# Multi-layer network with convolution, recurrence, state-space mixing, MLP and attention

A Trainium2 kernel in Tile, and a series of changes to it. Each change is traced through the code, then its result is given.

The kernel keeps the activations `h` as eight [128, 512] SBUF tiles, features on partitions and time along the free dimension. Weights stream through `prep` and `get_w`, are split into a rounded `hi` and a remainder `lo`, and `mm3` accumulates three float32r products per contraction block into a PSUM bank. The `even` layer runs a gated 31-tap convolution, pooled gates and a normalised output product; later layers run a linear recurrence, a state-space block, MLPs and banded attention with sinks. Buffers are tagged tiles with a fixed number of slots, freed at their last reader. Tracked dependencies order the engines, while `self.after()` and priorities steer the order of issue.

## The inputs

The reference program's inputs, by name, type and shape:

~~~text
x: float32 [1, 512, 1024]
norm_even: float32 [1, 1024]
w_in_even: float32 [1, 1024, 5120]
conv_a_w: float32 [1, 31, 1024]
conv_a_b: float32 [1, 1024]
ln_a_g: float32 [1, 1024]
ln_a_b: float32 [1, 1024]
pool_w: float32 [1, 4, 256, 256]
pool_b: float32 [1, 4, 256]
pool_scale: float32 [1, 1024]
w_out_even: float32 [1, 2048, 1024]
norm_odd: float32 [1, 1024]
w_in_odd: float32 [1, 1024, 3072]
conv_c_w: float32 [1, 4, 1536]
conv_c_b: float32 [1, 1536]
w_rg: float32 [1, 12, 128, 128]
b_rg: float32 [1, 1536]
w_ig: float32 [1, 12, 128, 128]
b_ig: float32 [1, 1536]
lru_lambda: float32 [1, 1536]
w_out_odd: float32 [1, 1536, 1024]
final_norm: float32 [1024]
p_2: float32 [2, 1, 512, 256]
norm_mix_2: float32 [2, 1024]
ssm_lambda_re_2: float32 [1, 64, 64]
ssm_lambda_im_2: float32 [1, 64, 64]
ssm_log_dt_2: float32 [1, 64]
ssm_b_re_2: float32 [1, 64, 64, 16]
ssm_b_im_2: float32 [1, 64, 64, 16]
ssm_c_re_2: float32 [1, 64, 16, 64]
ssm_c_im_2: float32 [1, 64, 16, 64]
ssm_d_2: float32 [1, 1024]
ssm_w_glu_2: float32 [1, 1024, 2048]
kv_norm_2: float32 [1024]
w_k_2: float32 [1024, 256]
w_v_2: float32 [1024, 256]
w_q_2: float32 [1, 1024, 1024]
attn_sinks_2: float32 [1, 16]
w_o_2: float32 [1, 1024, 1024]
norm_mlp_2: float32 [2, 1024]
w_up_2: float32 [2, 1024, 4096]
w_down_2: float32 [2, 4096, 1024]
norm_ple_2: float32 [2, 1024]
w_ple_gate_2: float32 [2, 1024, 1024]
w_ple_proj_2: float32 [2, 256, 1024]
norm_final_2: float32 [1024]
~~~

## The kernel

This version passes the check below. Parts that the changes do not touch are left out, as marked.

~~~python
from contextlib import ExitStack, contextmanager, nullcontext
import numpy as np
import concourse.bass as bass
import concourse.tile as tile
from concourse import mybir
F32 = mybir.dt.float32
F32R = mybir.dt.float32r
I32 = mybir.dt.int32
BF16 = mybir.dt.bfloat16
AF = mybir.ActivationFunctionType
ALU = mybir.AluOpType
PSUM = bass.MemoryType.PSUM
T = 512
D = 1024
KC = 31
def pack_w(w):
    k, n = w.shape
    return np.ascontiguousarray(w.reshape(k // 128, 128, n // 128, 128).transpose(2, 1, 0, 3)).reshape(n // 128, 128, k)
def group_w(w):
    n, p, k = w.shape
    c = 1024 // k
    return np.ascontiguousarray(w.reshape(n // c, c, p, k).transpose(0, 2, 1, 3)).reshape(n // c, p, 1024)
def cols(v):
    return np.ascontiguousarray(v.reshape(-1, 128).T)
class Vecs:
    def __init__(self):
        self.parts, self.at, self.n = [], {}, 0
    def add(self, name, a):
        self.at[name] = (self.n, a.shape[1])
        self.parts.append(a)
        self.n += a.shape[1]
    def array(self):
        return np.ascontiguousarray(np.concatenate(self.parts, axis=1))
PF = np.arange(1024).reshape(8, 8, 16).transpose(0, 2, 1).reshape(-1)
PT = np.arange(512).reshape(64, 8).T.reshape(-1)
QH = np.array([[(2 * kp) * 4 + i, (2 * kp + 1) * 4 + i] for kp in range(2) for i in range(4)]).reshape(-1)
QP = (QH[:, None] * 64 + np.arange(64)[None]).reshape(-1)
def gcols(v):
    return cols(v[PF])
def pair_n(a):
    r = a.reshape((32, 2, 64) + a.shape[2:])
    r = np.moveaxis(r, 0, 2)
    return np.ascontiguousarray(r).reshape((128, 32) + a.shape[2:])
def host_layout(i):
    f = {}
    f["xT"] = np.ascontiguousarray(i["x"][0].T[PF]).reshape(8, 128, T)
    f["w_in_even"] = pack_w(i["w_in_even"][0][PF])
    f["pool_w"] = group_w(np.stack([pack_w(i["pool_w"][0, g]) for g in range(4)]).reshape(8, 128, 256))
    f["w_out_even"] = pack_w(i["w_out_even"][0][:, PF])
    f["w_in_odd"] = pack_w(i["w_in_odd"][0][PF])
    f["w_rig"] = np.stack([i["w_rg"][0], i["w_ig"][0]], axis=2).reshape(12, 128, 256)
    f["w_out_odd"] = pack_w(i["w_out_odd"][0][:, PF])
    f["pT"] = np.stack([i["p_2"][0, 0][PT].T.reshape(2, 128, T), i["p_2"][1, 0].T.reshape(2, 128, T)])
    f["w_proj"] = np.stack([group_w(pack_w(i["w_ple_proj_2"][l][:, PF])) for l in range(2)])
    f["w_gate"] = np.stack([pack_w(i["w_ple_gate_2"][l][PF][:, PF]) for l in range(2)])
    f["w_up"] = np.stack([pack_w(i["w_up_2"][l][PF]) for l in range(2)])
    f["w_down"] = np.stack([pack_w(i["w_down_2"][l][:, PF]) for l in range(2)])
    g = i["ssm_w_glu_2"][0][PF]
    f["w_glu"] = pack_w(np.concatenate([g[:, :1024][:, PF], g[:, 1024:][:, PF]], axis=1))
    f["w_k"] = pack_w(i["w_k_2"][PF])
    f["w_v"] = np.ascontiguousarray(i["w_v_2"][PF].reshape(2, 4, 128, 256).transpose(0, 2, 1, 3)).reshape(2, 128, 1024)
    f["w_q"] = pack_w(i["w_q_2"][0][PF][:, QP])
    f["w_o"] = np.stack([group_w(pack_w(i["w_o_2"][0][QP[:512]][:, PF])), group_w(pack_w(i["w_o_2"][0][QP[512:]][:, PF]))])
    b = lambda n: pair_n(i[n][0]).reshape(128, 8, 64).transpose(1, 0, 2)
    c = lambda n: pair_n(i[n][0].transpose(0, 2, 1)).reshape(128, 8, 64).transpose(1, 0, 2)
    g = lambda a: np.repeat(a.reshape(32, 2, 1, 16), 64, axis=2).reshape(8, 4, 128, 16).transpose(0, 2, 1, 3).reshape(8, 128, 64)
    f["bc"] = np.ascontiguousarray(np.concatenate([b("ssm_b_re_2"), b("ssm_b_im_2"), c("ssm_c_re_2"), c("ssm_c_im_2"),
                                                   g(i["final_norm"]), g(i["norm_mix_2"][0])], axis=2))
    v = Vecs()
    v.add("g_even", gcols(i["norm_even"][0]))
    v.add("conv_a_w", np.ascontiguousarray(i["conv_a_w"][0].reshape(KC, 8, 128).transpose(2, 1, 0)).reshape(128, 8 * KC))
    v.add("conv_a_b", cols(i["conv_a_b"][0]))
    v.add("ln_g", cols(i["ln_a_g"][0]))
# ... lines 74 to 76 left out
    v.add("g_odd", gcols(i["norm_odd"][0]))
    v.add("conv_c_w", np.ascontiguousarray(i["conv_c_w"][0].reshape(4, 12, 128).transpose(2, 1, 0)).reshape(128, 48))
    v.add("conv_c_b", cols(i["conv_c_b"][0]))
    v.add("b_rg", cols(i["b_rg"][0]))
    v.add("b_ig", cols(i["b_ig"][0]))
    v.add("lam", cols(i["lru_lambda"][0]))
    v.add("log_dt", np.repeat(i["ssm_log_dt_2"][0].reshape(32, 2).T, 64, axis=0))
    v.add("lam_re", pair_n(i["ssm_lambda_re_2"][0]))
    v.add("lam_im", pair_n(i["ssm_lambda_im_2"][0]))
# ... lines 86 to 94 left out
    v.add("g_fin2", gcols(i["norm_final_2"]))
    v.add("sinks", np.repeat(i["attn_sinks_2"][0][QH].reshape(1, 16), 128, axis=0))
    f["vecs"] = v.array()
    c = Vecs()
    c.add("ident", np.eye(128, dtype=np.float32))
    fix = np.zeros((128, 30), np.float32)
    o = 0
    for w in (2, 4, 8, 16):
        fix[:, o:o + w] = w / np.minimum(np.arange(1, w + 1), w).astype(np.float32)
        o += w
    c.add("fix", fix)
    c.add("eye16", np.tile(np.eye(16, dtype=np.float32), (8, 1)))
    c.add("chunk", np.repeat(np.arange(64, dtype=np.float32)[None], 128, axis=0))
    c.add("half", np.repeat(np.repeat(np.eye(2, dtype=np.float32)[::-1], 64, axis=0), 16, axis=1))
    c.add("not0", np.repeat((np.arange(64) > 0).astype(np.float32)[None], 128, axis=0))
    f["consts"] = c.array()
    inv = np.float32(500000.0) ** (-np.arange(0, 16, 2, dtype=np.float32) / np.float32(16))
    ang = np.arange(T, dtype=np.float32)[None, :] * inv[:, None].astype(np.float32)
    cs, sn = np.cos(ang, dtype=np.float32), np.sin(ang, dtype=np.float32)
    ct, st = np.ones((2, 64, T), np.float32), np.zeros((2, 64, T), np.float32)
    ct[:, 0:8], ct[:, 8:16], st[:, 0:8], st[:, 8:16] = cs, cs, -sn, sn
    f["rope"] = np.stack([ct.reshape(128, T), st.reshape(128, T)])
    qi = np.arange(128)[:, None] + 128
    kj = np.arange(256)[None, :]
    band = (kj <= qi) & (qi - kj < 128)
    mask = np.where(band, 0.0, -1e30).astype(np.float32)
    first = np.where(kj <= qi - 128, 0.0, -1e30).astype(np.float32)
    f["mask"] = np.concatenate([mask, first], axis=1)
    return f, v.at, c.at
class Kern:
    LOOK = 3
    X0, X1, WARM, EARLY, EAGER = 0, (0, 1), 24, 0, 2
    SMALLP, BN = 3000, 0
    NACT, CACT = range(8), range(0, 8, 2)
    LNC, LNS = (6, 3), (7, 2)
    YA, LNP, SQB, TS = 3, 2, 3, (8, 0, 0)
    SQX, EPOS = (0, 2, 5), (0, 4)
    BOOST = 400
    on_pool = frozenset(range(107))
    def __init__(self, ctx, tc, I, O, vat, cat):
        self.tc, self.nc, self.I, self.O = tc, tc.nc, I, O
        self.vat, self.cat = vat, cat
        P = lambda name, bufs, **k: ctx.enter_context(tc.tile_pool(name=name, bufs=bufs, **k))
# ... lines 138 to 148 left out
    def uid(self):
        Kern._uid += 1
        return Kern._uid
    @contextmanager
    def phase(self, sq=("sq", 2), accs=1, **banks):
        u = self.uid()
        with self.tc.tile_pool(name=f"ps{u}", bufs=1, space=PSUM, reuse_waits="tile") as self.ps:
            with self.tc.tile_pool(name=f"l{u}", bufs=1, reuse_waits="tile") as self.p_l:
                self.banks, self.sq, self.accs = banks, sq, accs
                yield
    def H(self, name="h"):
        return self.p_h.tile([128, T], F32, tag="h", name=name)
    p_m = None
    def L(self, tag, bufs=1, dt=F32, shape=(128, T)):
        p = self.p_m if self.p_m and tag in ("acc", "sq", "rs") else self.p_l
        return p.tile(list(shape), dt, tag=tag, name=tag, bufs=bufs)
    def X(self):
        return [self.p_xg.tile([128, T], F32R, tag="xg", name="xg") for _ in range(2)]
    def LR(self, tag, bufs):
        return [self.L(tag, bufs, F32R) for _ in range(2)]
    def bank(self, tag="mm"):
        if tag == "st":
            return self.ps_st.tile([128, T], F32, tag="st", name="st")
        return self.ps.tile([128, T], F32, tag=tag, name=tag, bufs=self.banks[tag])
    def V(self, name, j=0, n=1):
        o, w = self.vat[name]
        return self.vecs[:, o + j:o + j + n]
    def act(self, out, in_, func, scale=1.0, bias=0.0):
        self.nc.scalar.activation(out=out, in_=in_, func=func, scale=scale, bias=bias)
    def tt(self, out, a, b, op, eng=None):
        (eng or self.nc.vector).tensor_tensor(out=out, in0=a, in1=b, op=op)
    def mul(self, out, a, b, eng=None):
        self.tt(out, a, b, ALU.mult, eng)
    def add(self, out, a, b, eng=None):
        self.tt(out, a, b, ALU.add, eng)
    def sub(self, out, a, b, eng=None):
        self.tt(out, a, b, ALU.subtract, eng)
    def stt(self, out, a, s, b, op0, op1):
        self.nc.vector.scalar_tensor_tensor(out=out, in0=a, scalar=s, in1=b, op0=op0, op1=op1)
    def ts(self, out, a, s1, op0, s2=None, op1=None, eng=None):
        (eng or self.nc.vector).tensor_scalar(out=out, in0=a, scalar1=s1, scalar2=s2, op0=op0, **({} if op1 is None else {"op1": op1}))
    def after(self, engine=mybir.EngineType.PE):
        return self.tc.issue_after([i for i in self.nc.cur_bb.bb.instructions if i.engine == engine][-1])
    def later(self, n):
        return self.tc.high_priority(offset=-n)
    def queue_w(self, ap, kt, tag=None):
        self.chunks.append((ap, kt, tag))
    def prep(self, n, tags=None):
# ... lines 197 to 201 left out
        with self.tc.high_priority(offset=self.BOOST if n > 3 else 0):
            raw = self.p_raw.tile([128, 1024], F32, tag="raw", name="raw")
            nc.sync.dma_start(out=raw[:, :w], in_=ap)
            hi = self.L(*tags[0], F32R, (128, m)) if tags else self.p_hi.tile([128, 1024], F32R, tag="hi", name="hi")
            self.act(hi[:, :w], raw[:, :w], AF.Copy)
            lo = self.L(*tags[1], F32R, (128, m)) if tags else self.p_lo.tile([128, 1024], F32R, tag="lo", name="lo")
            self.sub(lo[:, :w], raw[:, :w], hi.bitcast(F32)[:, :w], nc.gpsimd if n in self.on_pool else None)
        self.prepped[n] = (hi, lo)
    def get_w(self):
        n = self.next_get
        self.next_get += 1
        while self.next_prep <= min(n + self.LOOK, len(self.chunks) - 1, self.hold - 1):
            self.prep(self.next_prep)
            self.next_prep += 1
        return self.prepped.pop(n)
    def mm3(self, out, w, wk, x, start, stop):
        hi, lo = w
        xh, xl = x
        sl = slice(wk * 128, wk * 128 + 128)
        mm = self.nc.tensor.matmul
        mm(out, hi[:, sl], xh, start=start, stop=False)
        mm(out, hi[:, sl], xl, start=False, stop=False)
        mm(out, lo[:, sl], xh, start=False, stop=stop)
    def split(self, x, tiles, g=None):
        hi, lo = tiles
        if g is None:
            self.act(hi, x, AF.Copy)
            self.sub(lo, x, hi.bitcast(F32))
        else:
            self.act(hi, x, AF.Copy, scale=g)
            self.stt(lo, x, g, hi.bitcast(F32), ALU.mult, ALU.subtract)
        return hi, lo
    def mtile(self, xs, tag="mm", o=None):
        o = self.bank(tag) if o is None else o
        w = self.get_w()
        for k, x in enumerate(xs):
            self.mm3(o, w, k, x, k == 0, k == len(xs) - 1)
        return o
# ... lines 240 to 253 left out
    def sums(self, hs, w):
        n = w.shape[-1]
        st = self.bank("st")
        for k, h in enumerate(hs):
            q = self.p_xg.tile([128, T], F32, tag="xg", name="sq")
            self.act(q, h, AF.Square)
            for b in range(4):
                self.nc.tensor.matmul(st[:, b * n:b * n + n], q[:, b * 128:b * 128 + 128], w[:, k], start=k + b == 0, stop=k == 7 and b == 3)
        return st[:, 0:4 * n]
    def columns(self, acc, st, o):
        with self.tc.high_priority(offset=1500):
            for b in range(4):
                self.nc.tensor.matmul(st[:, o + b:o + b + 1], acc[:, b * 128:b * 128 + 128], self.ones[:, 0:1], start=True, stop=True)
    def rsqrt_col(self, v):
        w = v.shape[-1]
        s = self.p_s.tile([128, 16], F32, tag="rs", name="rs_s")
        y, e = s[:, 0:w], s[:, w:2 * w]
        with self.tc.high_priority(offset=1500):
            self.ts(y.bitcast(I32), v.bitcast(I32), -0.5, ALU.mult, float(0x5F3759DF), ALU.add)
            for _ in range(3):
                self.stt(e, y, -0.5, y, ALU.mult, ALU.mult)
                self.mul(e, e, v)
                self.stt(y, e, 1.5, y, ALU.add, ALU.mult)
        return y
    def rms_col(self, acc, eps=1e-6, tag="st"):
        st = self.bank(tag)
        self.columns(acc, st, 0)
        v = self.p_s.tile([128, 4], F32, tag="v", name="v_s")
        with self.tc.high_priority(offset=1500):
            self.ts(v, st[:, 0:4], 1.0 / D, ALU.mult, eps, ALU.add)
        return self.rsqrt_col(v)
    def spread_bank(self, d, tag="st"):
        with self.tc.high_priority(offset=1500):
            bc = self.bank(tag)
            for b in range(4):
                self.nc.tensor.matmul(bc[:, 128 * b:128 * b + 128], d[:, b:b + 1].to_broadcast([128, 128]), self.ident, start=True, stop=True)
        return bc
    def spread(self, d, bufs=1, tag="st"):
        out = self.L("rs", bufs)
        self.act(out, self.spread_bank(d, tag), AF.Copy)
        return out
    def rstd(self, hs, tag="st"):
        return self.spread(self.rms_col(self.square_sum(hs), tag=tag), tag=tag)
    def consts(self):
        nc = self.nc
        self.vecs = self.p_const.tile([128, self.I["vecs"].shape[1]], F32, name="vecs")
        nc.sync.dma_start(out=self.vecs, in_=self.I["vecs"])
        ct = self.p_const.tile([128, self.I["consts"].shape[1]], F32, name="ctile")
        nc.scalar.dma_start(out=ct, in_=self.I["consts"])
        C = lambda n: ct[:, self.cat[n][0]:self.cat[n][0] + self.cat[n][1]]
        self.ident, self.fix, self.eye16, self.chunk, self.not0 = (C(n) for n in ("ident", "fix", "eye16", "chunk", "not0"))
        self.half = C("half")
        self.halfpi = self.p_const.tile([128, 1], F32, name="halfpi")
        nc.gpsimd.memset(self.halfpi, 1.5707963267948966)
        self.ones = self.p_const.tile([128, 128], F32, name="ones")
        nc.vector.memset(self.ones, 1.0)
        o = self.bank("st")
        for _ in range(self.WARM):
            nc.tensor.matmul(o[:, 0:128], self.ones, self.ones, start=True, stop=True)
        warm = self.p_const.tile([128, 1], F32, name="warm")
        self.act(warm, self.halfpi, AF.Silu)
        self.tab, self.U, self.acc12 = [], [], []
    def load_x(self, ps=None):
        h = []
        for k in range(8):
            if ps is not None and k == self.X0:
                ps += self.proj_in(1, "big", 16)
            t = self.H("h")
            self.nc.sync.dma_start(out=t, in_=self.I["xT"][k])
            h.append(t)
            for _ in range(self.X1.count(k)):
                self.prep(self.next_prep)
                self.next_prep += 1
        return h
    def even(self, h, behind_norm, extra, tables):
        nc = self.nc
        hw = self.L("hw", 1, F32, (128, 8 * KC))
        self.ts(hw, self.V("conv_a_w", 0, 8 * KC), 0.5, ALU.mult)
        xu, acc = [], None
        for k in range(8):
# ... lines 334 to 336 left out
            else:
                self.act(q, h[k], AF.Square)
            xu.append(self.split(h[k], self.LR("big", 16), self.V("g_even", k)))
            if k == 0:
                acc = q
# ... lines 342 to 349 left out
        def more(i, ks):
            for k in ks:
                with self.after():
                    self.mm3(first[i], ws[i], k, xu[k], k == 0, k == 7)
        ws += [self.get_w() for _ in range(2)]
        more(2, range(self.EPOS[0]))
        st = self.bank("st")
        with self.after():
            self.columns(acc, st, 0)
        v = self.p_s.tile([128, 4], F32, tag="v", name="v_s")
# ... lines 360 to 366 left out
        more(2, range(self.EPOS[0], self.EPOS[1]))
        with self.after():
            rb = self.spread_bank(rc)
        rs = self.L("rs")
        with self.tc.high_priority(offset=1500):
            self.act(rs, rb, AF.Copy)
        more(2, range(self.EPOS[1], 8))
        more(3, range(8))
        xg = []
        for k in range(8):
            n = self.L("pl", 3)
            self.stt(n, h[k], self.V("g_even", k), rs, ALU.mult, ALU.mult)
            xg.append(self.split(n, self.X()))
        us = []
        for c in range(8):
            th = self.L("th", 2)
            u = self.L("b", 9)
            if c < self.EAGER:
                pv, pg = first[2 * c:2 * c + 2]
                self.mul(th, pg, rs)
                pg = th
                self.mul(u, pv, rs)
                pv = u
            else:
                pv = self.mtile(xg)
                pg = self.mtile(xg)
            self.act(th, pg, AF.Tanh, scale=0.5)
            self.stt(u, th, 1.0, pv, ALU.add, ALU.mult)
            us.append(u)
            if c == self.EAGER - 1:
                if self.BN == 2:
                    behind_norm()
                extra()
        csum = None
        with self.later(4000):
            for c in range(0, 8, 2):
                cs = (c, c + 1)
                ps = [self.bank("cv") for _ in cs]
                for j in range(KC - 2, -1, -1):
                    s = KC - 1 - j
                    for q, y in zip(cs, ps):
                        w = hw[:, q * KC + j:q * KC + j + 1]
                        if s == 1:
                            self.act(y[:, 1:], us[q][:, :T - 1], AF.Identity, scale=w, bias=self.V("conv_a_b", q))
# ... lines 411 to 413 left out
                for q, y in zip(cs, ps):
                    self.stt(us[q], us[q], hw[:, q * KC + KC - 1:q * KC + KC], y, ALU.mult, ALU.add)
                    if q == 1:
                        csum = self.L("b", 9)
                        self.add(csum, us[0], us[1])
                    elif q > 1:
                        self.add(csum, csum, us[q])
        conv = us
        yb, ds = [], {}
        def pooled(g):
            w = 2 << g
            ds[g] = []
            for c in range(2):
# ... lines 427 to 430 left out
                while sh < w:
                    n = self.L("pl", 3)
                    nc.scalar.copy(out=n[:, :sh], in_=cur[:, :sh])
                    self.add(n[:, sh:], cur[:, sh:], cur[:, :T - sh])
# ... lines 435 to 437 left out
                self.stt(v, cur, 1.0 / w, v, ALU.mult, ALU.subtract)
                ds[g].append(self.split(v, self.LR("d", 6)))
        pooled(0)
        for g in range(4):
            if g < 3:
                pooled(g + 1)
            gates = []
            for c in range(2):
                pg = self.mtile(xg)
                sg = self.L("gt", 3)
                self.act(sg, pg, AF.Silu)
                gates.append(sg)
            if g % 2 == 0:
                pw = self.get_w()
            for c in range(2):
                op = self.bank()
                for k in range(2):
                    self.mm3(op, pw, (g % 2) * 4 + c * 2 + k, ds[g][k], k == 0, k == 1)
                t = gates[c]
                self.stt(t, op, self.V("pool_b", 2 * g + c), t, ALU.add, ALU.mult)
                yb.append(self.split(t, self.LR("big", 16), self.V("pool_scale", 2 * g + c)))
        mu = self.bank("st")
        nc.tensor.matmul(mu, self.ones, csum, start=True, stop=True)
        qs = []
        for c in range(9):
            if c < 8:
                with self.after(mybir.EngineType.DVE) if c else nullcontext():
                    self.stt(conv[c], mu, -1.0 / D, conv[c], ALU.mult, ALU.add)
                q = self.L("sq", self.SQB)
                self.act(q, conv[c], AF.Square)
                qs.append(q)
            if c == 2:
                acc = self.L("acc")
            if c > 1:
                with self.after(mybir.EngineType.DVE):
                    self.add(acc, acc if c > 2 else qs[0], qs[c - 1])
        for m in range(8):
            o = self.mtile(yb)
            self.add(h[m], o, h[m])
        ga, ya = [], []
        for c in range(8):
            pg, w = self.bank(), self.get_w()
            for k in range(8):
                if (c, k) == self.LNC:
                    with self.after():
                        rc = self.rms_col(acc, 1e-5)
                    tables(1)
                if (c, k) == self.LNS:
                    with self.after():
                        lrs = self.spread(rc)
                with self.after() if self.LNC <= (c, k) <= self.LNS else nullcontext():
                    self.mm3(pg, w, k, xg[k], k == 0, k == 7)
            g = self.L("big", 16)
            self.act(g, pg, AF.Silu)
            ga.append(g)
        def normed(c):
            self.mul(conv[c], conv[c], lrs)
            self.act(conv[c], conv[c], AF.Silu, scale=self.V("ln_g", c), bias=self.V("ln_b", c))
        def gated(c):
            self.mul(conv[c], conv[c], ga[c])
        def halved(c):
            ya.append(self.split(conv[c], self.LR("big", 16)))
        for c in range(10 + self.LNP):
            for f, k in ((normed, c), (gated, c - self.LNP), (halved, c - self.LNP - 1)):
                if 0 <= k < 8:
                    with self.after(mybir.EngineType.DVE) if c else nullcontext():
                        f(k)
        tables(2)
        n = self.YA
        ws, os = [self.get_w() for _ in range(n)], [self.bank() for _ in range(n)]
        for k in range(8):
            for o, w in zip(os, ws):
                self.mm3(o, w, k, ya[k], k == 0, k == 7)
        for m in range(8):
            o = os[m] if m < n else self.mtile(ya)
            self.add(h[m], o, h[m])
        return h
    def queue_even(self):
        I = self.I
        w = I["w_in_even"]
# ... lines 518 to 531 left out
    G, LAG, XR = 2, 3, 2
    ODD_MS = (range(0, 7), range(7, 8))
    LRU = 300
    def queue_odd(self):
        I = self.I
        for n in range(-self.LAG, 12):
            if n + self.LAG < 12:
                self.queue_w(I["w_in_odd"][n + self.LAG], 8)
            if n >= 0:
                self.queue_w(I["w_rig"][n], 2, "wr")
                self.queue_w(I["w_in_odd"][12 + n], 8)
        for ms in self.ODD_MS:
            for q in range(2):
                for m in ms:
                    self.queue_w(I["w_out_odd"][m][:, 768 * q:768 * q + 768], 6)
    def odd(self, h):
        nc = self.nc
        xg = [self.split(h[k], self.X(), self.V("g_odd", k)) for k in range(8)]
        acc = self.square_sum(h)
        rs = None
        ysp = []
        heads = {}
        G = self.G
        for n in range(-self.LAG, 12):
            if n + self.LAG < 12:
                n += self.LAG
                px = self.mtile(xg)
                if rs is None:
                    rs = self.spread(self.rms_col(acc))
                xr = self.L("xr", self.XR)
                self.mul(xr, px, rs)
                xc = self.L("xc", 2 + self.LAG)
                self.act(xc, xr, AF.Identity, scale=self.V("conv_c_w", 4 * n + 3), bias=self.V("conv_c_b", n))
                for j in range(3):
                    s = 3 - j
                    self.stt(xc[:, s:], xr[:, :T - s], self.V("conv_c_w", 4 * n + j), xc[:, s:], ALU.mult, ALU.add)
                heads[n] = xc, self.split(xc, self.LR("xs", 2 + 2 * self.LAG))
                n -= self.LAG
            if n < 0:
# ... lines 571 to 573 left out
            pr, pi = self.bank("sp"), self.bank("sp")
            self.mm3(pr, wri, 0, xs, True, True)
            self.mm3(pi, wri, 1, xs, True, True)
            if n % G == 0:
                grp = [self.L(t, 2, F32, (128, G, T)) for t in ("x", "i", "gt")]
# ... lines 579 to 620 left out
    def odd_out(self, m, o, h):
# ... lines 622 to 624 left out
        if len(self.tab):
            r = self.L("xc", 2 + self.LAG)
            self.act(r.rearrange("p (s c) -> p s c", s=8), n.rearrange("p (s c) -> p s c", s=8)[:, ::-1], AF.Copy)
            du = self.dram.tile([128, T], F32, name=f"du{m}")
            self.nc.gpsimd.dma_start(out=du.rearrange("(s h) (g c) -> h g s c", s=8, g=8).rearrange("h g s c -> (h g) s c"),
                                     in_=r.rearrange("p (s c) -> p s c", s=8))
            U = self.p_xg.tile([128, 8, 64], F32, tag="xg", name="U")
# ... lines 632 to 658 left out
    def odd_vectors(self):
        P = lambda nm, dt=F32: self.L("sv_" + nm, 1, dt, (128, 12))
# ... lines 661 to 675 left out
        C = lambda nm, w: self.p_const.tile([128, w], F32, name=nm)
# ... lines 677 to 695 left out
    def table_small(self):
        nc = self.nc
        P = lambda n, dt=F32: self.L("ts_" + n, 1, dt, (128, 32))
# ... lines 699 to 747 left out
        m8, th8 = self.p_const.tile([128, 32], F32, name="m8"), P("th8")
# ... lines 749 to 755 left out
    SHARED, OWN, HOT, TLATE = 4, 8, 9000, 8000
    def tables(self, small):
        nc = self.nc
        Q = lambda n, w, bufs=1: self.L("tq_" + n, bufs, F32, (128, w))
# ... lines 760 to 769 left out
        for ft in range(8):
            eng = nc.gpsimd if ft < self.OWN else nc.vector
            eng2 = nc.gpsimd if ft < self.SHARED else nc.vector
            tS, tO, tM, tR = (self.dram.tile([p, w], F32, name=f"{n}{ft}")
# ... lines 774 to 785 left out
            for q in range(2):
# ... lines 787 to 813 left out
                F = lambda n, b=1: Q(n, 256, b).rearrange("p (a j h) -> p a j h", a=2, j=8)
                def cmul(out, a, b, c, d, op, eng):
                    u = F("u" if eng is nc.gpsimd else "u2")
                    self.tt(out, a, b, ALU.mult, eng)
                    self.tt(u, c, d, ALU.mult, eng)
                    self.tt(out, out, u, op, eng)
# ... lines 820 to 872 left out
    def proj_in(self, l, tag, bufs):
        ps = []
        for k in range(2):
            t = self.L(tag, bufs)
            self.nc.sync.dma_start(out=t, in_=self.I["pT"][l, k])
            ps.append(t)
        return ps
    def proj(self, l, ps, tag, bufs, out_tag, out_bufs):
        xs = [self.split(t, self.LR(tag, bufs)) for t in ps]
        out = self.dram.tile([8, 128, T], F32, name=f"proj{l}")
        w = []
        def block(m):
            if m % 4 == 0:
                w.append(self.get_w())
            o = self.bank()
            for k in range(2):
                self.mm3(o, w[-1], (m % 4) * 2 + k, xs[k], k == 0, k == 1)
            t = self.L(out_tag, out_bufs)
            self.act(t, o, AF.Copy)
            self.nc.scalar.dma_start(out=out[m], in_=t)
        return out, block
    def queue_proj(self, l):
        for c in range(2):
            self.queue_w(self.I["w_proj"][l, c], 8)
    hold = 10000
    def queue_glu(self):
        self.hold = len(self.chunks) + 2
        for m in range(8):
            self.queue_w(self.I["w_glu"][m], 8)
            self.queue_w(self.I["w_glu"][8 + m], 8)
    GLAG, FILL, AHEAD = 5, (4, 2, 1, 3, 1, 1, 1, 1, 1, 1), 1
    B0P = B1P = ()
    SEQ = 1
    def s5(self, h, fill, glu):
        nc = self.nc
        U = self.U
# ... lines 909 to 911 left out
        def enter(ft):
            tS, tO, tM, tR = self.tab[ft]
            S = self.L("x", 2, F32, (128, 2, 512))
            if ft % 2:
                O = [self.p_xg.tile([128, 4, 128], F32, tag="xg", name="O") for _ in range(2)]
            else:
                o = self.L("i", 2, F32, (128, 8, 128))
                O = o[:, 0:4], o[:, 4:8]
# ... lines 920 to 930 left out
        def rotations(*fts):
            for ft in fts:
                R = self.L("y", 24, F32, (128, 2, 256))
                nc.sync.dma_start(out=R.rearrange("p r n -> p (r n)"), in_=self.tab[ft][3])
                Rs.append(R)
# ... lines 936 to 940 left out
        def behind(f, *a, **k):
            with self.after():
                f(*a, **k)
        def fillers(n):
            for _ in range(n):
                behind(*next(blocks))
# ... lines 947 to 951 left out
        s = self.p_s.tile([128, 24], F32, tag="st", name="st_s")
# ... lines 953 to 981 left out
        def states(ft):
            S, O, M = live[ft]
# ... lines 984 to 991 left out
            C, N = (R[:, k].rearrange("p (a c) -> p a c", a=4) for k in range(2))
# ... lines 993 to 1016 left out
        def leave(ft):
# ... lines 1018 to 1030 left out
            dy = self.dram.tile([128, T], F32, name=f"dy{ft}")
# ... lines 1032 to 1045 left out
        def part(i, k):
            self.mm3(gb[i], gw[i], k, ys[k], k == 0, k == 7)
        enter(2)
        def advance(ft):
            states(ft)
            live["dve"] = [i for i in nc.cur_bb.bb.instructions if i.engine == mybir.EngineType.DVE][-1]
# ... lines 1052 to 1084 left out
    def glu(self, h, ys, gb):
        for m in range(8):
            pa, pb = (gb[2 * m + k] if m < 2 else self.mtile(ys) for k in range(2))
            s = self.L("xs", 2 + 2 * self.LAG)
            self.act(s, pb, AF.Tanh, scale=0.5)
            self.stt(s, s, 1.0, pa, ALU.add, ALU.mult)
            self.stt(h[m], s, 0.5, h[m], ALU.mult, ALU.add)
        return h
    def queue_mlp(self, l):
        I = self.I
        for half in range(2):
            for m in range(16):
                self.queue_w(I["w_up"][l, 16 * half + m], 8)
            for m in range(8):
                for q in range(2):
                    k = 2048 * half + 1024 * q
                    self.queue_w(I["w_down"][l, m][:, k:k + 1024], 8)
# ... lines 1102 to 1134 left out
    def rstd_of(self, acc):
        return self.spread(self.rms_col(acc))
    def queue_gate(self, l):
        for m in range(8):
            self.queue_w(self.I["w_gate"][l, m], 8)
# ... lines 1140 to 1165 left out
    def queue_attn(self):
        I = self.I
# ... lines 1168 to 1193 left out
    def attention(self, h):
        nc = self.nc
        mm = nc.tensor.matmul
        big = lambda: self.L("o", 4, F32R, (128, 4, T))
        xk = [self.split(h[k], self.X(), self.V("g_kv", k)) for k in range(8)]
        acc = self.square_sum(h, eng=nc.gpsimd if self.SQP else None)
        cosr, sinr = self.cosr, self.sinr = self.L("cosr"), self.L("sinr")
        (nc.scalar if self.ROPEQ else nc.gpsimd).dma_start(out=cosr, in_=self.I["rope"][0])
        (nc.scalar if self.ROPEQ else nc.gpsimd).dma_start(out=sinr, in_=self.I["rope"][1])
        mask = self.L("mask", 1, BF16, (128, 2, 256))
        idb = self.L("idb", 1, BF16, (128, 128))
        self.act(idb, self.ident, AF.Copy)
        self.swap = [self.L(f"swap{k}") for k in range(2)]
        mk = self.L("rq", self.RQ)
        vh, vl = (self.L(n, 1, F32R, (128, 4, 4, 128)) for n in ("vh", "vl"))
        with self.after(mybir.EngineType.Pool):
            nc.gpsimd.dma_start(out=mk, in_=self.I["mask"])
            self.act(mask.rearrange("p a k -> p (a k)"), mk, AF.Copy)
            for t in (*self.swap, vh.bitcast(F32), vl.bitcast(F32)):
                nc.gpsimd.memset(t, 0.0)
        ko = [self.mtile(xk, "sc") for _ in range(2)]
        rc = self.rms_col(acc)
        rs = self.spread(rc)
        self.mul(cosr, cosr, rs)
        self.mul(sinr, sinr, rs)
        ks = [self.roped(ko[n], n, self.LR("k", 4), 1.0) for n in range(2)]
        bigs = [big() for _ in range(4)]
        xq = [self.split(h[k], (bigs[k // 4][:, k % 4], bigs[2 + k // 4][:, k % 4]), self.V("g_mix1", k)) for k in range(8)]
        qs, live, outs = {}, {}, {}
        def query(n, part, tag="mm"):
            if part == 0:
                live["q"] = self.bank(tag), self.get_w()
            o, w = live["q"]
            for k in range(4 * part, 4 * part + 4):
                self.mm3(o, w, k, xq[k], k == 0, k == 7)
            if part:
                qs[n] = self.roped(o, n, self.LR("q", 8), 0.125)
        def project_v():
            vw = [self.get_w() for _ in range(2)]
            os = [self.bank(t)[:, 0:256] for t in ("sc", "tp", "tp", "pv")]
            for c in range(2):
                for b, o in enumerate(os):
                    for k in range(4 * c, 4 * c + 4):
                        wh, wl = (w[:, (k % 4) * 256:(k % 4) * 256 + 256] for w in vw[c])
                        xh, xl = (x[:, 128 * b:128 * b + 128] for x in xk[k])
                        mm(o, xh, wh, start=k == 0, stop=False)
                        mm(o, xl, wh, start=False, stop=False)
                        mm(o, xh, wl, start=False, stop=k == 7)
            for b, o in enumerate(os):
                ov = o.rearrange("p (a q d) -> p a q d", a=2, q=2)
                c = rc[:, b:b + 1]
                for q in range(2):
                    hi = vh[:, b, q::2, 64 * q:64 * q + 64]
                    lo = vl[:, b, q::2, 64 * q:64 * q + 64]
                    self.act(hi, ov[:, :, q], AF.Copy, scale=c)
                    self.stt(lo, ov[:, :, q], c, hi.bitcast(F32), ALU.mult, ALU.subtract)
        def scores(u):
            s, b = divmod(u, 4)
            kp, i2 = divmod(s, 2)
            k0 = max(b - 1, 0) * 128
            kh, kl = ks[kp]
            P = self.L("P", 2, F32, (128, 2, 2, 256))
            sm = self.p_s.tile([128, 24], F32, tag="sm", name="sm")
            mx, ng, su, es, den, rd = (sm[:, 4 * k:4 * k + 4] for k in range(6))
            f = lambda a: a.rearrange("p (q i) -> p q i", q=2)
            snk = self.V("sinks", 0, 16).rearrange("p (i q) -> p q i", q=2)[:, :, 2 * s:2 * s + 2]
            scs = [self.bank("sc").rearrange("p (i k) -> p i k", i=2) for _ in range(2)]
            for sc in scs:
                with self.after():
                    mm(sc, idb, mask[:, int(b == 0)].unsqueeze(1).to_broadcast([128, 2, 256]), start=True, stop=False)
            for i in range(2):
                for n in range(3):
                    for par, sc in enumerate(scs):
                        rows = slice(64 * par, 64 * par + 64)
                        x = qs[2 * s + i][n == 1][rows, 128 * b:128 * b + 128]
                        with self.after():
                            mm(sc[:, i], x, (kl if n == 2 else kh)[rows, k0:k0 + 256], start=False, stop=i == 1 and n == 2)
            for par, sc in enumerate(scs):
                nc.vector.tensor_reduce(out=mx[:, 2 * par:2 * par + 2], in_=sc, axis=mybir.AxisListType.X, op=ALU.max)
            self.tt(f(mx), f(mx), snk, ALU.max)
            self.ts(ng, mx, -1.0, ALU.mult)
            for j in range(4):
                nc.scalar.activation(out=P[:, j // 2, j % 2], in_=scs[j // 2][:, j % 2], func=AF.Exp, bias=ng[:, j:j + 1], accum_out=su[:, j:j + 1])
            self.add(f(es), snk, f(ng))
            self.act(es, es, AF.Exp)
            self.add(den, su, es)
            nc.vector.reciprocal(out=rd, in_=den)
            for j in range(4):
                p = P[:, j // 2, j % 2]
                if j % 2:
                    self.act(p, p, AF.Copy, scale=rd[:, j:j + 1])
                else:
                    self.ts(p, p, rd[:, j:j + 1], ALU.mult)
            live[u] = P
        def turned(u):
            s, b = divmod(u, 4)
            P = live[u]
            nk = 2 if b else 1
            pts = []
            for par in range(2):
                tp = self.bank("tp")
                for k in range(nk):
                    for i in range(2):
                        c = 256 * k + 128 * i
                        nc.tensor.transpose(out=tp[:, c:c + 128], in_=P[:, par, i, 128 * k:128 * k + 128], identity=self.ident)
                th, tl = self.LR("pt", 6)
                w = slice(0, 256 * nk)
                self.act(th[:, w], tp[:, w], AF.Copy)
                self.sub(tl[:, w], tp[:, w], th.bitcast(F32)[:, w])
                pts.append((th, tl))
            live[u] = pts
        def values(u):
            s, b = divmod(u, 4)
            kp, i2 = divmod(s, 2)
            pts = live.pop(u)
            if s % 2 == 0 and b == 0:
                outs[kp] = [self.X() for _ in range(4)] if kp == 0 else [big(), big()]
            nk = 2 if b else 1
            o = self.bank("pv")[:, 0:256]
            n = 0
            for par, (th, tl) in enumerate(pts):
                for k in range(nk):
                    kb = b - nk + 1 + k
                    wh, wl = vh[:, kb, 2 * kp + par], vl[:, kb, 2 * kp + par]
                    w = slice(256 * k, 256 * k + 256)
                    for l, r in ((wh, th), (wh, tl), (wl, th)):
                        mm(o, l, r[:, w], start=n == 0, stop=n == 6 * nk - 1)
                        n += 1
            o3 = o.rearrange("p (i t) -> p i t", i=2)
            c = slice(128 * b, 128 * b + 128)
            if kp:
                hi, lo = (x[:, 2 * i2:2 * i2 + 2, c] for x in outs[kp])
# ... lines 1326 to 1332 left out
        def output(kp, m, tag):
            if m % 2 == 0:
                live["w"] = self.get_w()
            o = self.bank(tag)
            for k in range(4):
                self.mm3(o, live["w"], (m % 2) * 4 + k, [x[:, k] for x in outs[kp]] if kp else outs[kp][k], k == 0, k == 3)
            self.add(h[m], o, h[m])
        def behind(f, *a):
            if self.FORCE:
                with self.after():
                    f(*a)
            else:
                f(*a)
        fill = iter([(query, n, p) for n in range(2, 8) for p in range(2)] + [(output, 0, m, "mm") for m in range(8)])
        if self.VF:
            project_v()
        for n in range(2):
            for p in range(2):
                query(n, p, ("mm", "sc")[n])
        if not self.VF:
            project_v()
# ... lines 1354 to 1374 left out
    SQP, RQ, VF, ROPEQ = 1, 2, 0, 1
    APRE = 2, 0
    AFILL = 2, 1, 1, 1, 1, 1, 1, 1, 1, 1, 1, 1, 1, 1, 1, 1
    ORDER = "sfvft"
    ORDER0 = "fsft"
    FORCE = True
    HALVES = slice(0, 256), slice(256, 512)
    def final(self, h):
# ... lines 1383 to 1395 left out
        with self.after(mybir.EngineType.DVE):
            for c in self.HALVES:
                bs = range(c.start // 128, c.stop // 128)
                st, bc = self.bank("st"), self.bank()
                v = self.p_s.tile([128, 4], F32, tag="v", name="v_s")
# ... lines 1401 to 1416 left out
    FPOOL = 0, 4
    def store(self, h):
        q = self.nc.sync, self.nc.scalar, self.nc.gpsimd
        for k in range(8):
            q[k % 2].dma_start(out=self.O["yT"][k], in_=h[k])
    def run(self, upto="final"):
# ... lines 1423 to 1460 left out
            def extra():
                if on("odd"):
                    with self.after(mybir.EngineType.DVE), self.later(3000):
                        self.odd_vectors()
                if on("s5"):
                    self.ft = self.tables(self.small)
                    tables(0)
            def behind_norm():
                if on("s5"):
                    if self.BN:
                        with self.after(mybir.EngineType.DVE):
                            self.small = next(small)
                    else:
                        self.small = next(small)
            def tables(i):
                if on("s5"):
                    with self.later(self.TLATE if i == 0 else 0), self.after(mybir.EngineType.DVE) if i else nullcontext():
                        for _ in range(self.TS[i]):
                            next(self.ft)
# ... lines 1480 to 1484 left out
                    def fill():
                        blocks = []
                        for l in range(1 if early else 2):
                            pj[l], block = self.proj(l, self.proj_in(l, "xs", 2 + 2 * self.LAG), "y", 24, "y", 24)
                            blocks += [(block, m) for m in range(8)]
                        return blocks
# ... lines 1491 to 1496 left out
        with self.tc.tile_pool(name="m", bufs=1, reuse_waits="tile") as self.p_m:
# ... lines 1498 to 1514 left out
def kernel(**inputs):
# ... lines 1516 to 1519 left out
    ins = {k: nc.dram_tensor(f"in_{k}", a.shape, mybir.dt.from_np(a.dtype), kind="ExternalInput").ap() for k, a in feeds.items()}
    outs = {"yT": nc.dram_tensor("out_yT", (8, 128, T), F32, kind="ExternalOutput").ap()}
# ... lines 1522 to 1530 left out
~~~

## The check

Each version is built for the chip and then run in the instruction-level simulator with its race detector on. The run must end, and the outputs must be finite and agree with the reference within bounds. A version can fail by a data race (a PSUM bank conflict among them), a semaphore race, a deadlock, NaN or inf, wrong values, a read of memory that it has not written, or a refusal by the build. The simulator fills memory that was never written with NaN and refuses most reads of bytes that still belong to an earlier tile. Tile gives a tile its slot at its first write; tiles of one tag take their slots in the order in which the code first writes them, while other ready work may be reordered; a deadlock over slots is found when the kernel is built.

## Change 1, to the kernel above

~~~diff
--- before.py
+++ after.py
@@ -456,6 +456,9 @@
                 t = gates[c]
                 self.stt(t, op, self.V("pool_b", 2 * g + c), t, ALU.add, ALU.mult)
                 yb.append(self.split(t, self.LR("big", 16), self.V("pool_scale", 2 * g + c)))
+        csum = self.L("b", 9)
+        for c in range(1, 8):
+            self.add(csum, csum if c > 1 else conv[0], conv[c])
         mu = self.bank("st")
         nc.tensor.matmul(mu, self.ones, csum, start=True, stop=True)
         qs = []
@@ -494,9 +497,10 @@
             self.mul(conv[c], conv[c], lrs)
             self.act(conv[c], conv[c], AF.Silu, scale=self.V("ln_g", c), bias=self.V("ln_b", c))
         def gated(c):
-            self.mul(conv[c], conv[c], ga[c])
+            v = ga[c].rearrange("p (t o) -> p o t", o=4)
+            self.mul(v, conv[c].rearrange("p (o t) -> p o t", o=4), v)
         def halved(c):
-            ya.append(self.split(conv[c], self.LR("big", 16)))
+            ya.append(self.split(ga[c], self.LR("big", 16)))
         for c in range(10 + self.LNP):
             for f, k in ((normed, c), (gated, c - self.LNP), (halved, c - self.LNP - 1)):
                 if 0 <= k < 8:
@@ -1257,19 +1261,19 @@
             mx, ng, su, es, den, rd = (sm[:, 4 * k:4 * k + 4] for k in range(6))
             f = lambda a: a.rearrange("p (q i) -> p q i", q=2)
             snk = self.V("sinks", 0, 16).rearrange("p (i q) -> p q i", q=2)[:, :, 2 * s:2 * s + 2]
-            scs = [self.bank("sc").rearrange("p (i k) -> p i k", i=2) for _ in range(2)]
-            for sc in scs:
-                with self.after():
-                    mm(sc, idb, mask[:, int(b == 0)].unsqueeze(1).to_broadcast([128, 2, 256]), start=True, stop=False)
-            for i in range(2):
-                for n in range(3):
-                    for par, sc in enumerate(scs):
-                        rows = slice(64 * par, 64 * par + 64)
-                        x = qs[2 * s + i][n == 1][rows, 128 * b:128 * b + 128]
-                        with self.after():
-                            mm(sc[:, i], x, (kl if n == 2 else kh)[rows, k0:k0 + 256], start=False, stop=i == 1 and n == 2)
-            for par, sc in enumerate(scs):
+            scs = []
+            for par in range(2):
+                rows = slice(64 * par, 64 * par + 64)
+                sc = self.bank("sc").rearrange("p (i k) -> p i k", i=2)
+                mm(sc, idb, mask[:, int(b == 0)].unsqueeze(1).to_broadcast([128, 2, 256]), start=True, stop=False)
+                for i in range(2):
+                    qh, ql = (x[rows, 128 * b:128 * b + 128] for x in qs[2 * s + i])
+                    a, c = kh[rows, k0:k0 + 256], kl[rows, k0:k0 + 256]
+                    mm(sc[:, i], qh, a, start=False, stop=False)
+                    mm(sc[:, i], ql, a, start=False, stop=False)
+                    mm(sc[:, i], qh, c, start=False, stop=i == 1)
                 nc.vector.tensor_reduce(out=mx[:, 2 * par:2 * par + 2], in_=sc, axis=mybir.AxisListType.X, op=ALU.max)
+                scs.append(sc)
             self.tt(f(mx), f(mx), snk, ALU.max)
             self.ts(ng, mx, -1.0, ALU.mult)
             for j in range(4):
~~~

The change sums the eight `conv` tiles into a new `csum` after the pooled gates, makes `gated` write into `ga[c]` through rearranged views that `halved` then splits, and builds each `sc` bank separately in `scores`. Two things are to be checked: whether tag `"b"` has a slot for the new `csum`, and whether `gated` pairs and stores elements in the time order that `ga[c]` and `h` use.

`self.L("b", 9)` already serves eight `u` tiles and the older `csum`, nine live together. The older `csum` is last touched when `us[7]` is added, earlier in the code, which frees its slot for the new one. Tag `"b"` holds.

In `gated`, position 4t+o of the gate meets position 128o+t of `conv[c]`, although both tiles are in plain time order. That pairing is wrong, but it needs a run to show, and the build fails first, over tag `"big"`.

`ga[c]` is now released only by `halved(c)`. At `halved(7)`, seven `ya` pairs hold 14 slots, `ga[7]` one and the last `hi` one: all 16. The write in `self.sub(lo, x, hi.bitcast(F32))` needs a seventeenth, and itself reads `ga[7]` and `hi`. Each `ya` tile is read by all eight outputs. The Trainium skill's PSUM page gives eight banks, each output fills one, and `"st"` has its own pool. So the eighth output awaits an earlier output's bank, whose `k == 7` product reads the missing `lo`. The circle is closed.

Verdict: it deadlocks.

Result: the version deadlocked.

~~~text
DeadlockException: Deadlock detected!
Tile hi_4038 (needed by I-4039, InstActivation from kernel.py::177) is waiting for a slot of tag 'hi' (without tag= or offset=, a tile's tag is its name) of pool 'whi' (bufs=3); all of that tag's slots are held by hi_3859, hi_3892, hi_3943.
Tile raw_4048 (needed by I-4049, InstDMACopy from kernel.py::204) is waiting for a slot of tag 'raw' (without tag= or offset=, a tile's tag is its name) of pool 'raw' (bufs=2); all of that tag's slots are held by raw_4036, raw_4042.
[cut]
~~~

## Change 2, to the kernel above

~~~diff
--- before.py
+++ after.py
@@ -1257,19 +1257,19 @@
             mx, ng, su, es, den, rd = (sm[:, 4 * k:4 * k + 4] for k in range(6))
             f = lambda a: a.rearrange("p (q i) -> p q i", q=2)
             snk = self.V("sinks", 0, 16).rearrange("p (i q) -> p q i", q=2)[:, :, 2 * s:2 * s + 2]
-            scs = [self.bank("sc").rearrange("p (i k) -> p i k", i=2) for _ in range(2)]
-            for sc in scs:
-                with self.after():
-                    mm(sc, idb, mask[:, int(b == 0)].unsqueeze(1).to_broadcast([128, 2, 256]), start=True, stop=False)
-            for i in range(2):
-                for n in range(3):
-                    for par, sc in enumerate(scs):
-                        rows = slice(64 * par, 64 * par + 64)
-                        x = qs[2 * s + i][n == 1][rows, 128 * b:128 * b + 128]
-                        with self.after():
-                            mm(sc[:, i], x, (kl if n == 2 else kh)[rows, k0:k0 + 256], start=False, stop=i == 1 and n == 2)
-            for par, sc in enumerate(scs):
+            scs = []
+            for par in range(2):
+                rows = slice(64 * par, 64 * par + 64)
+                sc = self.bank("sc").rearrange("p (i k) -> p i k", i=2)
+                mm(sc, idb, mask[:, int(b == 0)].unsqueeze(1).to_broadcast([128, 2, 256]), start=True, stop=False)
+                for i in range(2):
+                    qh, ql = (x[rows, 128 * b:128 * b + 128] for x in qs[2 * s + i])
+                    a, c = kh[rows, k0:k0 + 256], kl[rows, k0:k0 + 256]
+                    mm(sc[:, i], qh, a, start=False, stop=False)
+                    mm(sc[:, i], ql, a, start=False, stop=False)
+                    mm(sc[:, i], qh, c, start=False, stop=i == 1)
                 nc.vector.tensor_reduce(out=mx[:, 2 * par:2 * par + 2], in_=sc, axis=mybir.AxisListType.X, op=ALU.max)
+                scs.append(sc)
             self.tt(f(mx), f(mx), snk, ALU.max)
             self.ts(ng, mx, -1.0, ALU.mult)
             for j in range(4):
~~~

The change makes `scores` fill and reduce one `sc` bank per `par` in turn, with its matmuls no longer each in a `self.after()` of their own, instead of interleaving two banks. Two things are to be checked: whether each `sc` bank receives its mask matmul first and then all six products before `tensor_reduce` reads it, and whether both `sc` banks keep their slots until the `AF.Exp` activations have read them.

For each `par` the first writer of `sc` is the mask matmul, `start=True`, over `[128, 2, 256]`: all 512 columns. Six products with `start=False` follow, three per half: `qh` with `a`, `ql` with `a`, `qh` with `c`, the terms of the old `n` loop. Each overlaps bytes that the mask matmul wrote, so tracked dependencies keep it behind that matmul without `self.after()`. By the Trainium skill's PSUM page such a matmul adds where the written bits are set, and the mask matmul set them for every column. `tensor_reduce` reads both halves, so it follows all seven writes.

Each `AF.Exp` takes its bias from `ng`, and `self.tt(f(mx), f(mx), snk, ALU.max)` spans both reductions. Bank 0 is therefore held while bank 1 is filled and reduced, which needs two `"sc"` slots, exactly what the printed kernel needs for the same reason. Filling bank 1 reads only `idb`, `mask`, `qs` and `ks`, nothing derived from bank 0. Both banks stay until their two exponentials, and a later bank can take either slot only after those.

Verdict: it passes the check.

Result: the version passed the check.

## Change 3, on top of change 2

~~~diff
--- before.py
+++ after.py
@@ -385,8 +385,9 @@
                 pv, pg = first[2 * c:2 * c + 2]
                 self.mul(th, pg, rs)
                 pg = th
-                self.mul(u, pv, rs)
-                pv = u
+                m = self.L("pl", 3)
+                self.mul(m, pv, rs)
+                pv = m
             else:
                 pv = self.mtile(xg)
                 pg = self.mtile(xg)
~~~

The change makes the eager branch of `even` put the scaled `pv` in a new `"pl"` tile `m` instead of in `u`, so that `u` is first written by the following `stt`. Two things are to be checked: whether the three `"pl"` slots can serve each `m` between the tiles of the `xg` loop and those of `pooled`, and whether every `u` gets its `"b"` slot and its full product before the convolution reads it.

In the `xg` loop each `"pl"` tile `n` is written by one `stt` and read only by the `split` on the next line. `EAGER` is 2, so there are two `m` tiles, each written by `self.mul(m, pv, rs)` and read only by `self.stt(u, th, 1.0, pv, ALU.add, ALU.mult)` in the same iteration. In tag order the first `m` comes after eight `n` tiles and can reuse the sixth's slot, the second the seventh's. The tiles of `pooled` come after both. Each slot's last reader stands in the code before the next writer, so every wait points backwards and no circle forms.

The `u` tiles are still first written in order `c` = 0 to 7, now by the `stt`, with `csum` after them: eight plus one fit the nine `"b"` slots. `m` receives all 512 columns of `pv` times `rs`, and the `stt` writes all 512 of `u`. `us.append(u)` keeps that tile, so the convolution's reads of `us[q]` carry a tracked dependence on the finished product.

Verdict: it passes the check.

Result: the version passed the check.

## Change 4, on top of change 2

~~~diff
--- before.py
+++ after.py
@@ -456,6 +456,9 @@
                 t = gates[c]
                 self.stt(t, op, self.V("pool_b", 2 * g + c), t, ALU.add, ALU.mult)
                 yb.append(self.split(t, self.LR("big", 16), self.V("pool_scale", 2 * g + c)))
+        csum = self.L("b", 9)
+        for c in range(1, 8):
+            self.add(csum, csum if c > 1 else conv[0], conv[c])
         mu = self.bank("st")
         nc.tensor.matmul(mu, self.ones, csum, start=True, stop=True)
         qs = []
@@ -494,9 +497,11 @@
             self.mul(conv[c], conv[c], lrs)
             self.act(conv[c], conv[c], AF.Silu, scale=self.V("ln_g", c), bias=self.V("ln_b", c))
         def gated(c):
-            self.mul(conv[c], conv[c], ga[c])
+            v, ga[c] = ga[c], self.L("d", 6)
+            p4 = lambda x: x.rearrange("p (t o) -> p t o", o=4)
+            self.mul(p4(ga[c]), conv[c].rearrange("p (o t) -> p t o", o=4), p4(v))
         def halved(c):
-            ya.append(self.split(conv[c], self.LR("big", 16)))
+            ya.append(self.split(ga[c], self.LR("big", 16)))
         for c in range(10 + self.LNP):
             for f, k in ((normed, c), (gated, c - self.LNP), (halved, c - self.LNP - 1)):
                 if 0 <= k < 8:
~~~

The change sums the `conv` tiles into a new `csum` after the pooled gates and makes `gated` write its product through rearranged views into a `"d"` tile that replaces `ga[c]` and is split by `halved`. Two things are to be checked: whether the views in `gated` match `conv[c]`, the gate and `h` at equal time steps, and whether the six `"d"` slots free up for all eight products.

`p4` maps index [t, o] of the gate `v` and of the new `ga[c]` to position 4t+o. The view `conv[c].rearrange("p (o t) -> p t o", o=4)` maps [t, o] to position 128o+t. The tiles in `conv` are `us`, products with `xu` or `xg`, and the tap `self.act(y[:, 1:], us[q][:, :T - 1]` shifts them by one position for one time step. They are therefore in plain time order, as the gates from `xg[k]` are. 4t+o equals 128o+t only when 127o = 3t, that is at positions 0 and 511. The other 510 time steps multiply a gate by the convolution of another step.

For `"d"`, `gated(k)` writes a tile that `halved(k)` reads one iteration later, so two are live at once among six slots, and the pooled pairs were last read by earlier matmuls. `csum` takes the slot its predecessor left. Nothing blocks, so the misplaced products go through `halved` into `ya`, and `self.add(h[m], o, h[m])` adds them to `h` at the wrong steps.

Verdict: it gives wrong values.

Result: the version gave wrong values.

~~~text
output 0 (1, 512, 1024): relative error 1.123e+00 (under 2e-2 is asked for); farthest at (0, 46, 795): 28.762731552124023 for -14.301755905151367
~~~
